# A change to a kernel

A Trainium2 kernel in raw Bass. Each change is traced through the code before it is run; then its result is given, and at the end why.

## The inputs

From the reference program:

~~~python
D_MODEL = 2048
BATCH = 1
SEQ = 256
DEPTH = 2
GRID_W = 64
CTX_LEN = 256
D_MIX = D_MODEL
SGU_WIDTH = D_MIX // 2
SGU_GROUPS = 8
SGU_GROUP_DIM = SGU_WIDTH // SGU_GROUPS
CHUNK = 128
ATTN_WIDTH = D_MIX - SGU_WIDTH
HEAD_DIM = 128
N_Q_HEADS = ATTN_WIDTH // HEAD_DIM
N_KV_HEADS = 2
KV_WIDTH = N_KV_HEADS * HEAD_DIM
Q_BLOCK = 128
ROPE_THETA = 10000.0
EPS = 1e-6
SPLIT_POINTS = (
    SGU_WIDTH,
    2 * SGU_WIDTH,
    3 * SGU_WIDTH,
    3 * SGU_WIDTH + ATTN_WIDTH,
    3 * SGU_WIDTH + ATTN_WIDTH + KV_WIDTH,
    3 * SGU_WIDTH + ATTN_WIDTH + 2 * KV_WIDTH,
)
KV_START = SPLIT_POINTS[3]
KV_END = SPLIT_POINTS[5]
D_IN = SPLIT_POINTS[5] + ATTN_WIDTH
CHUNK_2 = 64
N_EVEN = (DEPTH + 1) // 2
N_ODD = DEPTH // 2
ROPE_THETA_2 = 500000.0
NORM_EPS = 1e-5
A_HEADS = 8
A_HEAD_DIM = 128
A_ROPE_DIM = A_HEAD_DIM // 4
A_NOPE_DIM = A_HEAD_DIM - A_ROPE_DIM
A_V_DIM = 128
A_WIDTH = A_HEADS * A_V_DIM
A_Q_RANK = 512
A_KV_RANK = 256
IDX_HEADS = 16
IDX_DIM = 64
def setup_inputs(seed=0):
    out = dict(first_inputs(seed))
    for name, value in second_inputs(seed + 1).items():
        if name != "x":
            out[name + "_2"] = value
    return out
def setup_inputs(seed=0):
    import zlib
    import numpy as np
    out = dict(_drawn_inputs(seed))
    spreads = {}
    factors = {'ctx': 2.713,
     'norm_w': 3.719,
     'b_mod': 3.207,
     'b_sgu': 5.991,
     'v_norm_w': 7.041,
     'q_norm_w': 8.0,
     'k_norm_w': 8.0,
     'norm_xattn_2': 8.0,
     'norm_mem_2': 8.0,
     'final_norm_2': 23.643,
     'dsa_cq_norm_2': 3.555,
     'dsa_ckv_norm_2': 8.0,
     'dsa_kidx_norm_2': 3.547,
     'rwkv_w2_2': 3.675,
     'rwkv_a0_2': 3.6,
     'rwkv_k_k_2': 117.491,
     'rwkv_k_a_2': 17.704,
     'rwkv_ln_w_2': 25.082,
     'rwkv_ln_b_2': 28.987,
     's5_lam_re_2': 64.0,
     's5_lam_im_2': 22.176,
     's5_log_dt_2': 25.2,
     's5_b_re_2': 30.728,
     's5_b_im_2': 31.28,
     's5_c_re_2': 30.744,
     's5_c_im_2': 31.008,
     's5_b_glu_2': 200.0,
     'norm_ffn_2': 8.0,
     's5_w_glu_2': 38.224,
     'odd_w_in_2': 8.0,
     'odd_w_out_2': 8.0,
     's5_d_2': 8.0}
    for name, (base, spread) in spreads.items():
        noise = np.random.default_rng([zlib.crc32(name.encode()), seed]).standard_normal(out[name].shape)
        drawn = base * np.exp(spread * noise) if base else spread * noise
        out[name] = jnp.asarray(drawn.astype(out[name].dtype))
    for name, factor in factors.items():
        out[name] = (out[name] * factor).astype(out[name].dtype)
    return out
~~~

## The kernel

This version passes the check below. Parts that the changes do not touch are left out, as marked.

~~~python
from contextlib import ExitStack, contextmanager
from collections import defaultdict
import numpy as np
import concourse.bass as bass
from concourse import mybir
from concourse.alu_op_type import AluOpType as ALU
ACT = mybir.ActivationFunctionType
AX = mybir.AxisListType.X
F32 = mybir.dt.float32
F32R = mybir.dt.float32r
I32 = mybir.dt.int32
P = 128
# ... lines 13 to 16 left out
CH = 512
RING = 8
KS = 2
HD = 128
B1_COLS, B1_HALF = 5632, 1024
# ... lines 22 to 24 left out
RC = 32
# ... lines 26 to 39 left out
        self.e, self.sem, self.own = e, sem, own
# ... lines 41 to 43 left out
        return v if self.i is None or name not in self.slopes else self.i * self.slopes[name] + v
    def inc(self, ins, name=None):
        name = name or self.own
        ins.then_inc(self.sem(name), 1)
        self.cnt[name] += 1
        self.last = (name, self.cnt[name])
        return ins
    def sync(self):
        self.e.wait_ge(self.sem(self.last[0]), self.at(*self.last))
    def need(self, name, k=1):
        self.seen[name] += k
        self.e.wait_ge(self.sem(name), self.at(name, self.seen[name]))
    def flag(self, name):
        self.sync()
        self.e.nop().then_inc(self.sem(name), 1)
        self.cnt[name] += 1
    @contextmanager
    def loop(self, n, slopes):
        before = {k: self.cnt[k] + self.seen[k] for k in slopes}
# ... lines 63 to 78 left out
    def __init__(self, name, w, k, cols, tiles, owner, lead=0, split=True, unroll=False):
        self.name, self.w, self.tiles, self.owner, self.split = name, w, tiles, owner, split
# ... lines 81 to 106 left out
def two_blocks(nc, I, out, stop=None, dbg=None, dump=()):
    ctx = ExitStack()
    with ctx:
        sems = {}
        def sem(name):
            if name not in sems:
                sems[name] = ctx.enter_context(nc.semaphore(name))
            return sems[name]
# ... lines 115 to 132 left out
        rope = sb("rope", [P, 2, TT, HD])
# ... lines 134 to 140 left out
        qk_w = sb("qk_w", [P, 2, 2, HD])
# ... lines 142 to 149 left out
        stat = sb("stat", [P, 80])
        stat2 = sb("stat2", [P, 80])
        att_s = sb("att_s", [P, 16])
        stage = sb("stage", [P, 2, CH])
        prob = sb("prob", [P, 2, CH])
        prob_t = sb("prob_t", [P, 2, 4, P])
        cond = stage[:, 1, 0:2 * KT]
        angle = stage[:, 0, 0:256].rearrange("p (a b) -> p a b", b=64)
        trig = sb("trig", [P, 2, 48])
        mod_s = prob_t[:, :, :, :].rearrange("p a b c -> p a (b c)")
# ... lines 160 to 169 left out
        q_d = dram("q_d", (2 * SEQ, B1_HALF))
        def shaped(v, *shape):
            if len(shape) == 1:
                return v
            names = "abcd"[:len(shape)]
            return v.rearrange(f"p ({' '.join(names)}) -> p {' '.join(names)}", **dict(zip(names[1:], shape[1:])))
        def view(off, *shape):
            return shaped(big[:, off:off + int(np.prod(shape))], *shape)
        def pair(off, *shape):
            n = int(np.prod(shape))
            hi, lo = pairs[off, n]
            return Pair(shaped(hi[:, :], *shape), shaped(lo[:, :], *shape), view(off + n, *shape))
        x4_in = view(0, 4, D)
        x4_b1 = view(16384, 4, D)
        feat4 = pair(0, KT, 4 * P)
        xn4 = [[view(16384 + D * t, D) for t in range(4)],
               [view(24576 + D * t if t < 2 else 16384 + D * t, D) for t in range(4)]]
        mixes = [view(16384, 4, D), view(20480, 2, D)]
        vb = view(24576, 4, B1_HALF)
        qbs = [view(0, 4, B1_HALF), view(26624, 2, B1_HALF)]
        kvb = view(28672, 4, 512)
# ... lines 191 to 198 stand in the diff
        x4 = view(0, TT, D)
        feat = pair(4096, KT, SEQ)
        hid_t = pair(12288, FFN // 2 // P, SEQ)
        HID = [stage, prob]
        xn2 = view(16384, TT, D)
        memb = view(20480, TT, D)
        C1 = {"norm_w0": 0, "norm_w1": 16, "norm_mix0": 32, "norm_mix1": 48, "norm_xattn0": 64, "norm_xattn1": 80,
              "norm_mem0": 96, "norm_mem1": 112}
        C2 = {"norm_ffn0": 0, "norm_ffn1": 16, "s5_d": 32, "s5_b_glu": 48,
              "b_sgu0": 64, "b_sgu1": 72, "cq": 80}
        ROWS2 = 84
        CONSTS, ROWS = 15, 2 + len(C1) + len(C2)
        def col(name, n=KT):
            t, at = (cols1, C1[name]) if name in C1 else (cols2, C2[name])
            return t[:, at:at + n]
        def mod_col(layer, cond, part):
            at = ((layer * 2 + cond) * 2 + part) * KT
            return modc[:, at:at + KT]
        W = lambda name, i=None: I[name] if i is None else I[name][i]
# ... lines 218 to 226 left out
        for l in range(2):
# ... lines 228 to 239 left out
            g.append(Gemm(f"kv{l}", W("w_in", l), D, chunks(4096, 4608), 4, "act_free"))
            g.append(Gemm(f"zb{l}", W("w_in", l), D, chunks(4608, 5632), t, "act_free"))
            b1_items[l] += [("kv", g[-2], 0), ("zb", g[-1], 0, l)]
# ... lines 243 to 272 left out
        def b1_units(layer):
            units, mix = [], mixes[layer]
            for t in ([0, 1, 2, 3] if layer == 0 else [0, 1]):
                keys = [0, 1, 2, 3] if t < 2 else [2, 3]
                for h in range(8):
                    units.append(dict(
                        q=q_t[:, h, t * P:(t + 1) * P], k=k_t[:, h // 4, keys[0] * P:(keys[-1] + 1) * P],
                        v=[kvb[:, j, 256 + (h // 4) * HD:256 + (h // 4 + 1) * HD] for j in keys],
                        out=mix[:, t, B1_HALF + h * HD:B1_HALF + (h + 1) * HD], gated=True, bias=None))
# ... lines 282 to 288 left out
        def xat_units():
            return [dict(q=xa_qt[:, h, t * P:(t + 1) * P], k=xa_kt[:, h, :],
                         v=[xa_kv[:, j, 512 + h * HD:512 + (h + 1) * HD] for j in range(TT)],
                         out=xa_o[:, t, h * HD:(h + 1) * HD], gated=False, bias=None)
# ... lines 293 to 303 left out
        d_uk = view(6144, 2, 8, HD)
# ... lines 305 to 316 left out
        def dsa_units():
            return [dict(q=d_qt[:, h, t * P:(t + 1) * P], k=d_kt[:, h, :],
                         v=[d_v[:, j, h * HD:(h + 1) * HD] for j in range(TT)],
                         out=ya[:, t, h * HD:(h + 1) * HD], gated=False, bias=d_bias[:, t, :])
# ... lines 321 to 344 left out
        w_o = stage
# ... lines 346 to 366 left out
        def _(sp):
# ... lines 368 to 370 left out
            def load(g, w_cols, s, slot):
                kt = g.chunk_slots()[s]
                src = g.w[s * KS * P:(s * KS + kt) * P, :].rearrange("(q p) n -> p q n", p=P)
                n0, width = w_cols
                sp.dma_start(ring[:, slot, 1, 0:kt, 0:width], src[:, :, bass.ds(n0, width)]) \
# ... lines 376 to 420 left out
        def _(pool):
            L = Eng(pool, sem, "pool_step")
            def dma(dst, src, name):
                with nc.allow_non_contiguous_dma(reason="small constant"):
                    pool.dma_start(dst, src).then_inc(sem(name), 16)
            def row(src, n):
                return src.rearrange("(o n) -> o n", o=1).to_broadcast([P, n])
# ... lines 428 to 435 left out
            dma(invf[:, :], row(I["const_invf"], 24), "consts")
            dma(frame[:, :], row(I["start_frame_2"], 1), "consts")
            for l in range(2):
                dma(qk_w[:, l, 0], row(I["q_norm_w"][l], HD), "consts")
                dma(qk_w[:, l, 1], row(I["k_norm_w"][l], HD), "consts")
            dma(x4_in[:, 0:2], I["x"][0].rearrange("(t p) d -> p t d", p=P), "x_in")
            dma(x4_in[:, 2:4], I["ctx"][0].rearrange("(t p) d -> p t d", p=P), "x_in")
            for l in range(2):
                if f"b1_{l}" not in stages:
                    continue
                if l == 0:
                    for n, item in enumerate(b1_items[0]):
                        if item[0] == "mod" and MODS[item[1]][1] >= 8:
                            ml, mc = MODS[item[1]]
                            L.need("gate_chunk")
                            for j in range(4):
                                dma(g_d[ml, j][:, (mc - 8) * CH:(mc - 7) * CH], mod_s[32 * j:32 * j + 2, item[1] % 2], f"g_out{item[1] % 2}")
                        if item[0] == "in" and item[2] >= 6:
                            c = item[2] - 6
# ... lines 455 to 471 stand in the diff
                    L.need("mix_turned")
                    dma(x4_b1[:, 0:2], I["x"][0].rearrange("(t p) d -> p t d", p=P), "gate_in")
                    dma(x4_b1[:, 2:4], I["ctx"][0].rearrange("(t p) d -> p t d", p=P), "gate_in")
            if "even" in stages:
                L.need("x_norm_even")
                dma(x_d.rearrange("(t p) d -> p t d", p=P), x4_b1[:, 0:2], "x_out")
                pool.wait_ge(sem("x_out"), 16)
                L.need("even_h")
                dma(d_ckw, row(I["dsa_ckv_norm_2"][0], 256), "dsa_in")
                dma(d_kiw, row(I["dsa_kidx_norm_2"][0], 64), "dsa_in")
                L.need("uk_zero")
                for rt in range(2):
                    dma(d_uk[:, rt, :, 32:128], I["dsa_w_uk_2"][0][rt * P:(rt + 1) * P], "dsa_in")
                L.need("dsa_done")
                L.need("shift_zero")
                for t in range(TT):
                    dma(w_sh[1:P, t], hb[0:P - 1, t, A_COLS:], "shift_in")
                dma(w_sh[0:1, 1], hb[P - 1:P, 0, A_COLS:], "shift_in")
                for j, name in enumerate(("w0", "a0", "k_k", "k_a")):
                    dma(w_row[:, j], row(I[f"rwkv_{name}_2"][0], B_W), "rwkv_in")
                dma(w_row[:, 4], row(I["rwkv_r_k_2"][0].rearrange("h d -> (h d)"), B_W), "rwkv_in")
                dma(w_w2[0:64, 0], I["rwkv_w2_2"][0], "rwkv_in")
                dma(w_w2[0:64, 1], I["rwkv_a2_2"][0], "rwkv_in")
                for half, (c0, cw) in enumerate(((0, 2048), (2048, 1312))):
                    dma(w_mu[half], row(I["rwkv_mu_2"][0, c0:c0 + cw], cw), "mu_in")
                    if half == 0:
                        L.need("mu_used")
                for t in range(TT):
                    L.need("arbk_ready")
# ... lines 501 to 504 left out
                L.need("rows_done")
                dma(w_g2a[:, 0], I["rwkv_g2_2"][0, 0:P], "g2_in")
                dma(w_g2a[0:32, 1], I["rwkv_g2_2"][0, P:160], "g2_in")
                for c in range(NRC):
                    L.need("a_ready")
# ... lines 510 to 515 left out
                L.need("solved")
# ... lines 517 to 529 left out
                for c in range(NRC):
                    L.need("o_ready")
# ... lines 532 to 540 left out
                dma(w_ln[:, 0], row(I["rwkv_ln_w_2"][0], B_W), "o_in")
                dma(w_ln[:, 1], row(I["rwkv_ln_b_2"][0], B_W), "o_in")
                L.need("rwkv_done")
                dma(x4, x_d.rearrange("(t p) d -> p t d", p=P), "x_back")
            for l in range(2):
                if l == 1 and "odd" in stages:
                    L.need("lr_free")
                    for s, d in ((I["s5_lam_re_2"], s_lr[0:64, 0]), (I["s5_lam_im_2"], s_lr[0:64, 1])):
                        dma(d, s[0].rearrange("(r g) p -> r (g p)", g=2), "lam_in")
                    dma(s_ld, row(I["s5_log_dt_2"][0], P), "lam_in")
                    L.need("s5_free")
# ... lines 552 to 555 left out
                    L.need("x_norm_odd")
                    dma(x_d.rearrange("(t p) d -> p t d", p=P), x4, "x_out")
                    pool.wait_ge(sem("x_out"), 32)
                    L.need("s5_done")
                    dma(x4, x_d.rearrange("(t p) d -> p t d", p=P), "x_back")
                if f"xat{l}" in stages:
                    L.need("mem_free")
                    dma(memb, I["mem_2"][0].rearrange("(t p) d -> p t d", p=P), "mem_in")
            if "final" in stages:
                L.need("fin_free")
                dma(view(8192, D), row(I["final_norm_2"], D), "fin_in")
                for t in range(TT):
                    L.need("y_ready")
# ... lines 569 to 571 left out
        def _(pe):
# ... lines 573 to 660 left out
            def turn(blocks, freed="tp_free"):
# ... lines 662 to 667 left out
                for j, b in enumerate(blocks):
# ... lines 669 to 679 left out
            def attend(units):
                n = len(units)
                score_at, turned = {}, {}
                for i in range(n + 2):
# ... lines 684 to 688 left out
                    if 0 <= i - 1 < n:
# ... lines 690 to 695 left out
                        turned[i - 1] = turn([prob[:, (i - 1) % 2, j * P:(j + 1) * P] for j in range(len(u["v"]))], "prob_turned")
                    if i >= 2:
# ... lines 698 to 700 left out
                        for j, v in enumerate(u["v"]):
                            mm = pe.matmul(bank[:, 0:HD], prob_t[:, (i - 2) % 2, j, :], v,
# ... lines 703 to 708 left out
            def project(item):
                if item[0] == "rows":
# ... lines 711 to 713 left out
                kind, n = item[0:2]
# ... lines 715 to 720 left out
                        bank = begin("dve_free")
                        for k in range(4):
                            mm = pe.matmul(bank[:, 2 * k:2 * k + 2], mod_s[:, n % 2, k * P:(k + 1) * P], sel[:, :],
                                           start=True, stop=True)
                        E.inc(mm, "cols_full")
                else:
                    gemm(n, feat_lhs(feat4))
            if "load" in stages:
                pe.wait_ge(sem("cond_in"), 48)
                turn([rows_c[0:32, :]])
            if "mod" in stages:
                E.need("silu_ready")
                for item in mod_items:
                    project(item)
            def block1(l):
                g_out = gemms[f"b1_{l}"][-1]
                mix, qb = mixes[l], qbs[l]
                turn_all(lambda t: xn4[l][t], 4, D)
                E.need("feat_ready")
# ... lines 740 to 746 stand in the diff
                for t in range(tiles):
                    E.need("vn_ready")
                    for half in range(2):
                        bank = begin("dve_free")
                        for j in range(4):
                            g = half * 4 + j
                            mm = pe.matmul(bank[:, j * P:(j + 1) * P], sgu_t[:, g, :], vb[:, t, g * P:(g + 1) * P],
                                           start=True, stop=True)
                        E.inc(mm, "unit_full")
                for t in range(4):
                    E.need("qk_ready")
                    if t < tiles:
                        for h in (0, 4):
                            turn([qb[:, t, (h + j) * HD:(h + j + 1) * HD] for j in range(4)])
                    turn([kvb[:, t, j * HD:(j + 1) * HD] for j in range(2)])
                E.need("qkt_ready")
                attend(b1_units(l))
                turn_all(lambda t: mix[:, t, :], tiles, D)
                pe.wait_ge(sem("g8_in"), 16 * (l + 1))
# ... lines 766 to 771 left out
                gemm(g_out, feat_lhs(feat4))
            def even():
                g_in, g_uq, g_qi, g_uv, g_out = gemms["even"]
# ... lines 775 to 813 left out
                gemm(g_out, feat_lhs(feat_e))
            def rwkv():
# ... lines 816 to 860 left out
                ts = [slice(0, RC), slice(64, 64 + RC)]
# ... lines 862 to 870 left out
                for c in range(NRC):
# ... lines 872 to 877 left out
                    heads("dve_free", lambda hp, o: state(hp, o, 0) + [(w_G[c % 2][ts[o], hp, 0, :], kbv[ts[o], 1, hp, :])])
                    E.need("z_ready")
                    heads("dve_free", lambda hp, o: [(w_tt[ts[o], c * 8 + hp, :], w_z[ts[o], hp * 64:hp * 64 + 64])], at=RC)
# ... lines 881 to 931 left out
            def odd():
                g_in, g_glu, g_out = gemms["odd"]
# ... lines 934 to 949 left out
                for b in range(NB + 1):
                    if b < NB:
                        ts = slice(b * S5_STEP, (b + 1) * S5_STEP)
                        for k0 in range(0, KT, per_bank // 2):
                            banks = [begin("act_free") for _ in range(4)]
                            for j in range(4):
                                rows = slice(32 * j, 32 * j + 32)
                                for n in range(per_bank):
                                    k, ri = k0 + n // 2, n % 2
                                    mm = pe.matmul(banks[j][:, n * S5_STEP:(n + 1) * S5_STEP],
                                                   s_B[rows, k, ri, :], s_ut[rows, k, ts], start=True, stop=True)
# ... lines 961 to 981 left out
                gemm(g_out, feat_lhs(s_zs))
# ... lines 983 to 997 left out
        def _(act):
# ... lines 999 to 1046 left out
            def evac(g, fn, **kw):
                def empty(c, i):
                    n0, width = g.cols[c][0] - g.cols[0][0], g.cols[c][1]
                    if not isinstance(i, int):
                        n0 = i * (g.body * CH) + n0
                    for t in range(g.tiles):
                        fn(c, bass.ds(n0, width), t, take("gemm_full")[:, 0:width])
                    if g.name[:2] == "up" and c:
                        hi_parts(TT, CH, lambda t, k, n: hidden(c - 1, i, g.body, t))
                stream(g, empty, **kw)
            def hidden(c, i, body, t):
                at = 4 * c if isinstance(i, int) else i * (4 * body) + 4 * c
                return hid_t.at_reg(at, 4, slice(t * P, (t + 1) * P))
            def hi_parts(tiles, width, dst):
                if isinstance(dst, Pair):
                    d = dst
                    dst = lambda t, k, n: d.at(k, n, slice(t * P, (t + 1) * P))
                for t in range(tiles):
                    for k in range(0, width // P, 4):
                        d_ = dst(t, k, min(4, width // P - k))
                        E.need("raw_ready")
                        E.inc(f(d_.hi, d_.raw, ACT.Copy), "hi_ready")
            def copy_to(dst):
                return lambda c, cs, t, bank: E.inc(f(dst[:, t, cs], bank, ACT.Copy), "act_free")
            def square_sums(src, junk, tiles, eps_col):
                for t in range(tiles):
# ... lines 1073 to 1081 stand in the diff
                for i in range(n + 2):
                    if i < n:
                        u, s = units[i], i % 2
                        E.need("nmax_ready")
                        nk = u["k"].shape[-1]
                        if u["bias"] is None:
                            bank = take("score_full")
                            E.inc(f(prob[:, s, 0:nk], bank[:, 0:nk], ACT.Exp, bias=att_s[:, s:s + 1], scale=HD ** -0.5,
                                    accum_out=att_s[:, 2 + s:3 + s]), "act_free")
                        else:
                            skip("score_full", 1)
                            E.inc(f(prob[:, s, 0:nk], prob[:, s, 0:nk], ACT.Exp, bias=att_s[:, s:s + 1],
                                    accum_out=att_s[:, 2 + s:3 + s]), "p_ready")
                    if 0 <= i - 1 < n:
                        w = len(units[i - 1]["v"]) * P
                        bank, count = prob_turns[turn_n]
                        turn_n += 1
                        act.wait_ge(sem("tp_full"), count)
                        if i >= 3:
                            E.need("pv_full")
                        E.inc(f(prob_t[:, (i - 1) % 2].rearrange("p k t -> p (k t)")[:, 0:w], tp[bank][:, 0:w], ACT.Copy), "prob_turned")
# ... lines 1103 to 1126 left out
            def project(item, to_mix=None):
                if item[0] == "rows":
                    return
                kind, n = item[0:2]
                if kind == "mod":
                    def keep(c, cs, t, bank):
                        if n >= 2:
# ... lines 1134 to 1136 left out
                            else:
                                E.need(f"g_out{n % 2}", 64)
# ... lines 1139 to 1149 left out
                elif kind == "in":
                    evac(n, lambda c, cs, t, bank: to_mix(item[2] + c, cs, t, bank), unroll=True)
                elif kind == "kv":
                    E.need("za_used", 2)
                    evac(n, lambda c, cs, t, bank: E.inc(f(kvb[:, t], bank, ACT.Copy), "act_free"))
                else:
                    evac(n, lambda c, cs, t, bank: E.inc(
                        f(mixes[item[3]][:, t, B1_HALF + c * CH:B1_HALF + (c + 1) * CH], bank, ACT.Silu), "act_free"))
            if "mod" in stages:
                for item in mod_items:
                    project(item)
            def block1(l):
                g_out = gemms[f"b1_{l}"][-1]
                mix, qb, tiles = mixes[l], qbs[l], g_out.tiles
# ... lines 1164 to 1171 left out
                n_q = [0]
                def to_mix(c, cs, t, bank):
                    n0 = c * CH
                    if c < 2:
                        E.inc(f(mix[:, t, n0:n0 + CH], bank, ACT.Gelu_apprx_tanh), "act_free")
                    elif c < 4:
                        E.inc(f(vb[:, t, n0 - 1024:n0 - 1024 + CH], bank, ACT.Gelu_apprx_tanh), "act_free")
                    elif c < 6:
                        if za[0] >= 2:
                            E.need("za_used")
                        E.inc(f(stage[:, za[0] % 2], bank, ACT.Silu), "act_free")
                        E.flag("za_ready")
                        za[0] += 1
                    elif l == 0:
                        if n_q[0] >= 2:
                            E.need(f"q_out{n_q[0] % 2}", 16)
                        E.inc(f(prob[:, n_q[0] % 2], bank, ACT.Copy), "act_free")
                        E.flag("q_chunk")
                        n_q[0] += 1
                    else:
# ... lines 1192 to 1199 stand in the diff
                skip("unit_full", 8)
                stream(g_out)
            def even():
                g_in, g_uq, g_qi, g_uv, g_out = gemms["even"]
                E.need("x_ready")
                square_sums(lambda t: x4_b1[:, t], lambda t: xn_e[:, t], TT, 1)
                hi_parts(TT, D, feat_e)
                def to_hb(c, cs, t, bank):
                    if c == 7 and t == 1:
                        E.need("x_out", 16)
                    E.inc(f(hb[:, t, cs], bank, ACT.Copy), "act_free")
                evac(g_in, to_hb)
                E.flag("even_h")
                root(6)
                evac(g_uq, lambda c, cs, t, bank: E.inc(f(d_q[:, t, c * CH:(c + 1) * CH], bank, ACT.Copy), "act_free"))
                evac(g_qi, lambda c, cs, t, bank: E.inc(f(d_qi[:, t, c * CH:(c + 1) * CH], bank, ACT.Copy), "act_free"))
                evac(g_uv, lambda c, cs, t, bank: E.inc(f(d_v[:, t, c * CH:(c + 1) * CH], bank, ACT.Copy), "act_free"))
                E.flag("dsa_proj")
                for h in range(8):
                    E.inc(f(d_kt[:, h, :], take("unit_full")[:, 0:SEQ], ACT.Copy), "act_free")
# ... lines 1220 to 1223 left out
                slots = [stage[:, 0], stage[:, 1], prob[:, 0], prob[:, 1]]
# ... lines 1225 to 1232 left out
                for t in range(TT):
# ... lines 1234 to 1242 left out
                    root(B_H)
# ... lines 1244 to 1261 left out
                for c in range(NRC):
# ... lines 1263 to 1266 left out
                    for o in range(2):
                        ts = slice(64 * o, 64 * o + RC)
                        E.inc(f(w_o[ts, c % 2], banks[o][ts, :], ACT.Copy), "act_free")
                    E.flag("o_ready")
                root(2 * B_H)
                hi_parts(TT, D, feat_e)
                stream(g_out)
# ... lines 1274 to 1301 left out
            def odd():
                g_in, g_glu, g_out = gemms["odd"]
# ... lines 1304 to 1316 left out
                for b in range(NB + 1):
# ... lines 1318 to 1326 left out
                    if b:
                        ts = slice((b - 1) * S5_STEP, b * S5_STEP)
                        for h, k0 in enumerate(range(0, KT, per_bank)):
                            skip("unit_full", 1)
                            E.need("y_ready_s5")
                            E.inc(f(s_ut[:, k0:k0 + per_bank, ts], stage[:, h].rearrange("p (k t) -> p k t", t=S5_STEP),
# ... lines 1333 to 1344 left out
                stream(g_out)
# ... lines 1346 to 1363 left out
        def _(dve):
            E = Eng(dve, sem, "dve_step")
# ... lines 1366 to 1380 left out
            def tt(out, a, b, op, name=None):
                return E.inc(dve.tensor_tensor(out, a, b, op), name)
            def ts(out, a, s1, s2, op0, op1=None, name=None):
                ins = dve.tensor_scalar(out, a, s1, s2, op0, op1) if op1 is not None else dve.tensor_scalar(out, a, s1, s2, op0)
                return E.inc(ins, name)
            def stt(out, a, s, b, op0, op1, name=None):
                return E.inc(dve.scalar_tensor_tensor(out=out, in0=a, scalar=s, in1=b, op0=op0, op1=op1), name)
            def along(v, n):
                return v.unsqueeze(2).to_broadcast([v.shape[0], v.shape[1], n])
            def over(v, k):
                return v.unsqueeze(1).to_broadcast([v.shape[0], k, v.shape[1]])
            def blocks(v, d):
                return v.rearrange("p (h d) -> p h d", d=d)
            def norm(src, dst, tiles, name="src_ready"):
                E.need("sd_ready")
                E.inc(dve.reciprocal(stat2[:, 0:tiles], stat2[:, 0:tiles]))
                E.sync()
                for t in range(tiles):
                    ts(dst(t), src(t), stat2[:, t:t + 1], None, ALU.mult, name=name)
# ... lines 1400 to 1434 left out
            def turn_split(dst, tiles, width, scale=None, shift=None):
                todo = []
                for t in range(tiles):
                    for k in range(0, width // P, 4):
# ... lines 1439 to 1443 left out
                        else:
                            tt(d.raw, bank, along(scale(t)[:, k:k + n], P), ALU.mult, "dve_step" if shift else "raw_ready")
                        if shift is not None:
                            E.sync()
                            tt(d.raw, d.raw, along(shift(t)[:, k:k + n], P), ALU.add, "raw_ready")
# ... lines 1449 to 1453 left out
            def turn_evac(dst, tiles, width, scale=None, shift=None):
                for t in range(tiles):
                    for k in range(0, width // P, 4):
# ... lines 1457 to 1461 left out
                        else:
                            tt(d, bank, along(scale(t)[:, k:k + n], P), ALU.mult, "tp_free")
                        if shift is not None:
                            E.sync()
                            tt(d, d, along(shift(t)[:, k:k + n], P), ALU.add)
# ... lines 1467 to 1476 left out
            def means(out, src, heads, d, sq):
                tt(sq, src, src, ALU.mult)
                E.sync()
                E.inc(dve.tensor_reduce(out, blocks(sq, d), AX, ALU.add))
            def attend(units):
                nonlocal g_n, t_n
                n = len(units)
                for i in range(n + 2):
                    if i < n:
                        u, s = units[i], i % 2
                        nk = u["k"].shape[-1]
                        if u["bias"] is None:
# ... lines 1489 to 1493 left out
                            ts(att_s[:, s:s + 1], att_s[:, 4 + s:5 + s], -HD ** -0.5, None, ALU.mult, name="nmax_ready")
                        else:
                            bank = take("score_full")
                            stt(prob[:, s, 0:nk], bank[:, 0:nk], HD ** -0.5, u["bias"], ALU.mult, ALU.add, "dve_free")
                            E.sync()
                            E.inc(dve.tensor_reduce(att_s[:, 4 + s:5 + s], prob[:, s, 0:nk], AX, ALU.max))
                            E.sync()
                            ts(att_s[:, s:s + 1], att_s[:, 4 + s:5 + s], -1.0, None, ALU.mult, name="nmax_ready")
                    if 0 <= i - 1 < n:
                        E.need("tp_full")
                        t_n += 1
                        E.inc(dve.reciprocal(att_s[:, 8 + (i - 1) % 4:9 + (i - 1) % 4], att_s[:, 2 + (i - 1) % 2:3 + (i - 1) % 2]))
                    if i >= 2:
# ... lines 1507 to 1509 left out
                        if u["gated"]:
                            stt(u["out"], bank[:, 0:HD], att_s[:, r:r + 1], u["out"], ALU.mult, ALU.mult, "dve_free")
                        else:
                            ts(u["out"], bank[:, 0:HD], att_s[:, r:r + 1], None, ALU.mult, name="dve_free")
                E.sync()
            def wrap(ang, r, rc):
# ... lines 1516 to 1518 left out
                ts(rc, ang, 1.0 / TWO_PI, magic, ALU.mult, ALU.add)
                E.sync()
                ts(rc, rc, -magic, None, ALU.add)
# ... lines 1522 to 1527 left out
                ts(rc, r, TWO_PI / 4, TWO_PI / 2, ALU.add, ALU.is_gt)
                E.sync()
                ts(rc, rc, -TWO_PI, TWO_PI / 4, ALU.mult, ALU.add)
# ... lines 1531 to 1533 left out
                for v in (r, rc):
                    ts(v, v, top, -top, ALU.min, ALU.max)
            if "load" in stages:
# ... lines 1537 to 1545 left out
                E.inc(dve.tensor_copy(stat[:, 0:TT], posi[:, :]))
                E.sync()
                for t in range(TT):
                    ts(angle[:, 2, 24 * t:24 * t + 24], invf[:, :], stat[:, t:t + 1], None, ALU.mult)
# ... lines 1550 to 1553 left out
            def project(item, hook=None):
                nonlocal t_n
                if item[0] == "rows":
# ... lines 1557 to 1562 left out
                kind, n = item[0:2]
# ... lines 1564 to 1576 left out
                            tt(at, bank[:, :, z], cols3[:, 32 * l + 4 * c:32 * l + 4 * c + 4], ALU.add, "dve_free" if z else None)
                        if part:
                            E.sync()
                            for z in range(2):
                                at = mod_col(l, z, part)[:, k0:k0 + 4]
                                stt(at, at, 1.0, col(f"norm_w{l}")[:, k0:k0 + 4], ALU.add, ALU.mult)
                        E.sync()
                else:
                    stream(n, hook, unroll=True)
            if "mod" in stages:
                for item in mod_items:
                    project(item)
            def block1(l):
                g_out = gemms[f"b1_{l}"][-1]
                tiles = g_out.tiles
                mix, qb = mixes[l], qbs[l]
                norm(lambda t: (x4_b1 if l else x4_in)[:, t], lambda t: xn4[l][t], 4)
                turn_split(feat4, 4, D, lambda t: mod_col(l, t // 2, 1), lambda t: mod_col(l, t // 2, 0))
                def gate_u(c, i):
                    for t in range(tiles if c in (4, 5) else 0):
# ... lines 1597 to 1629 stand in the diff
                        for j in range(4):
                            g = half * 4 + j
                            m = mix[:, t, g * P:(g + 1) * P]
                            stt(m, bank[:, j * P:(j + 1) * P], col(f"b_sgu{l}", 8)[:, g:g + 1], m, ALU.add, ALU.mult,
                                "dve_free" if j == 3 else None)
                for t in range(4):
                    k = blocks(kvb[:, t, 0:256], HD)
                    parts = [(k, 2, stat2[:, 64 + t * 2:66 + t * 2], 1)]
                    if t < tiles:
                        parts.append((blocks(qb[:, t], HD), 8, stat2[:, 32 + t * 8:40 + t * 8], 0))
                    for v, n, r, w in parts:
                        tt(v, v, along(r, HD), ALU.mult)
                        E.sync()
                        tt(v, v, over(qk_w[:, l, w], n), ALU.mult)
                        E.sync()
                        if t < TT:
                            rot = sq[:, 0:n * HD]
                            for a in range(2):
                                half = lambda z, x: z.rearrange("p h (r a d) -> p h r a d", r=2, a=2)[:, :, :, x, :]
                                sin = rope[:, 1, t].rearrange("p (r a d) -> p r a d", r=2, a=2)[:, :, a, :]
                                for hh in range(2):
                                    pick = lambda z, x: z.rearrange("p h (r a d) -> p h r a d", r=2, a=2)[:, :, hh, x, :]
                                    tt(pick(blocks(rot, HD), a), pick(v, 1 - a), over(sin[:, hh], n), ALU.mult)
                            E.sync()
                            tt(v, v, over(rope[:, 0, t], n), ALU.mult)
                            E.sync()
                            tt(v, v, blocks(rot, HD), ALU.add)
                            E.sync()
# ... lines 1658 to 1679 left out
                def add_gated(c, i):
                    for t in range(tiles):
                        bank = take("gemm_full")
                        cs = slice(c * CH, (c + 1) * CH)
                        tt(stage[:, t % 2], bank[:, :], gate[:, t // 2, cs], ALU.mult, "dve_free")
                        E.sync()
                        tt(x4_b1[:, t, cs], x4_b1[:, t, cs], stage[:, t % 2], ALU.add)
                stream(g_out, add_gated, unroll=True)
# ... lines 1688 to 1698 left out
            def even():
                g_in, g_uq, g_qi, g_uv, g_out = gemms["even"]
# ... lines 1701 to 1709 left out
                for t in range(TT):
                    for j, (c0, cw) in enumerate(((0, 512), (512, 256), (800, 64))):
# ... lines 1712 to 1714 left out
                        s = stat[:, 3 * t + j:3 * t + j + 1]
                        E.inc(dve.tensor_reduce(s, d_tmp[:, 0:cw], AX, ALU.add))
                        E.sync()
                        ts(s, s, 1.0 / cw, 1e-5, ALU.mult, ALU.add)
                E.flag("ms_ready")
                E.need("sd_ready")
                E.inc(dve.reciprocal(stat2[:, 0:6], stat2[:, 0:6]))
# ... lines 1722 to 1724 left out
                for t in range(TT):
                    for j, (c0, cw) in enumerate(((0, 512), (512, 256), (800, 64))):
                        v = hb[:, t, c0:c0 + cw]
                        dst = v if j < 2 else d_kid[:, t, 0:64]
                        ts(dst, v, stat2[:, 3 * t + j:3 * t + j + 1], None, ALU.mult)
# ... lines 1730 to 1732 left out
                    ts(hb[:, t, 864:880], hb[:, t, 864:880], 0.25 * 0.125, None, ALU.mult)
# ... lines 1734 to 1740 left out
                for t in range(TT):
                    cs = slice(t * P, (t + 1) * P)
                    sq = lambda b, n: b[:, 0:n * P].rearrange("p (k t) -> p k t", t=P)
                    tt(d_cqt[:, :, cs], sq(turned(), 4), along(col("cq", 4), P), ALU.mult, "tp_free")
                    E.inc(dve.tensor_copy(d_ckt[:, :, cs], sq(turned(), 2)), "tp_free")
# ... lines 1746 to 1754 left out
                for t in range(TT):
                    q = blocks(d_q[:, t], HD)
                    rotate(q[:, :, 0:16], q[:, :, 16:32], trig[:, t, 0:16], trig[:, t, 24:40], d_tmp, 8, 16)
                    q = blocks(d_qi[:, t], 64)
# ... lines 1759 to 1765 left out
                slots = [stage[:, 0], stage[:, 1], prob[:, 0], prob[:, 1]]
                for t in range(TT):
                    score = d_score[:, t]
                    for hp in range(8):
                        E.need("rl_ready")
                        r = slots[(t * 8 + hp) % 4]
                        for o in range(2):
# ... lines 1773 to 1775 left out
                            if h == 0:
                                ts(score, r[:, 0:SEQ], w, None, ALU.mult)
# ... lines 1778 to 1792 left out
                    ts(d_bias[:, t], work, TAKEN, None, ALU.is_equal)
                    E.sync()
                    ts(d_bias[:, t], d_bias[:, t], -1.0, 1e30, ALU.add, ALU.mult)
# ... lines 1796 to 1802 left out
                residual(g_out)
            def rwkv():
# ... lines 1805 to 1820 left out
                for t in range(TT):
# ... lines 1822 to 1836 left out
                    means(stat[:, 0:B_H], T1, B_H, B_D, T2)
                    E.sync()
                    ts(stat[:, 0:B_H], stat[:, 0:B_H], 1e-24, None, ALU.max, name="ms_ready")
                    E.need("sd_ready")
                    E.inc(dve.reciprocal(stat2[:, 0:B_H], stat2[:, 0:B_H]))
                    E.sync()
                    tt(blocks(T1, B_D), blocks(T1, B_D), along(stat2[:, 0:B_H], B_D), ALU.mult)
# ... lines 1844 to 1851 left out
                    E.inc(dve.tensor_reduce(w_bon[:, t], blocks(T2, B_D), AX, ALU.add))
# ... lines 1853 to 1879 left out
                for c in range(NRC):
                    if c >= 2:
                        E.need(f"a_out{c % 2}", 32)
                    for o in range(2):
                        rs = slice(64 * o, 64 * o + RC)
                        bank = take("unit_full")
                        tt(blocks(w_a[rs, c % 2], RC), blocks(bank[rs, 0:8 * RC], RC), strict(o, 8), ALU.mult, "dve_free")
# ... lines 1887 to 1901 left out
                def within(c):
# ... lines 1903 to 1907 left out
                    for o in range(2):
                        bank = take("unit_full")[us[o], 0:8 * RC]
                        tt(G[us[o], :, 1, :], blocks(bank, RC), over(mask32[us[o], RC:], 8), ALU.mult, "dve_free")
                    E.flag("G_ready")
                within(0)
                for c in range(NRC):
# ... lines 1914 to 1916 left out
                    for o in range(2):
                        ts(w_kbv[c % 2][us[o], 1].rearrange("p h d -> p (h d)"), take("unit_full")[us[o], :], -1.0, None,
                           ALU.mult, name="dve_free")
                    E.flag("u_ready")
                    if c < NRC - 1:
# ... lines 1922 to 1931 left out
                        tt(new, new, along(w_pc[:, :, c], B_D), ALU.mult)
# ... lines 1933 to 1936 left out
                for t in range(TT):
                    o = hb[:, t, R0:R0 + B_W]
                    m = stat[:, t * B_H:(t + 1) * B_H]
                    E.inc(dve.tensor_reduce(m, blocks(o, B_D), AX, ALU.add))
                    E.sync()
                    ts(m, m, 1.0 / B_D, None, ALU.mult)
                    E.sync()
                    tt(blocks(o, B_D), blocks(o, B_D), along(m, B_D), ALU.subtract)
                    E.sync()
                    means(m, o, B_H, B_D, w_t[:, 0])
                    E.sync()
                    ts(m, m, 1.0 / B_D, 64e-5, ALU.mult, ALU.add)
                    E.sync()
                E.flag("ms_ready")
                E.need("sd_ready")
                E.inc(dve.reciprocal(stat2[:, 0:2 * B_H], stat2[:, 0:2 * B_H]))
                E.sync()
                for t in range(TT):
                    o, g, v = (hb[:, t, x:x + B_W] for x in (R0, K0, V0))
                    tt(blocks(w_t[:, 0], B_D), blocks(v, B_D), along(w_bon[:, t], B_D), ALU.mult)
                    tt(blocks(o, B_D), blocks(o, B_D), along(stat2[:, t * B_H:(t + 1) * B_H], B_D), ALU.mult)
# ... lines 1958 to 2009 left out
            def odd():
                g_in, g_glu, g_out = gemms["odd"]
# ... lines 2012 to 2024 left out
                ts(lam(0), lam(0), -1e-4, None, ALU.min)
# ... lines 2026 to 2039 left out
                ts(lam(9), lam(7), -1.0, None, ALU.add)
                E.sync()
                E.inc(dve.reciprocal(lam(10), lam(10)))
# ... lines 2043 to 2055 left out
                ts(s_l2[:, 1, 1], lam(8), -1.0, None, ALU.mult)
                E.sync()
                E.need("s5_in", 64)
                t1, t2 = (x[:, :, :].rearrange("p a b -> p (a b)").rearrange("p (r i) -> p r i", i=16) for x in (stage, prob))
                for ri in range(2):
                    E.inc(dve.memset(s_be[ri], 0.0))
                    tt(t1, (s_br, s_bi)[ri], along(lam(2), 16), ALU.mult)
                    tt(t2, (s_bi, s_br)[ri], along(lam(5), 16), ALU.mult)
# ... lines 2064 to 2068 left out
                for ri in range(2):
                    for g in range(2):
                        ts(s_ce[ri][:, :, g, :], s_cn[ri], gmask[:, g:g + 1], -1.0 if ri else 1.0, ALU.mult, ALU.mult)
# ... lines 2072 to 2091 left out
                        dve.wait_ge(sem("dve_step"), E.at("dve_step", E.cnt["dve_step"] - 1))
                        tt(re_im[:, :, :, k], both, s_l2[:, :, :, k], ALU.mult)
                    for k in halves:
                        dve.wait_ge(sem("dve_step"), E.at("dve_step", E.cnt["dve_step"] - 1))
                        tt(h[:, :, k], h[:, :, k], re_im[:, 0, :, k], ALU.add)
                    for k in halves:
                        dve.wait_ge(sem("dve_step"), E.at("dve_step", E.cnt["dve_step"] - 1))
# ... lines 2099 to 2104 left out
                for b in range(NB + 1):
# ... lines 2106 to 2112 left out
                    if b:
                        ts_ = slice((b - 1) * S5_STEP, b * S5_STEP)
                        for h, k0 in enumerate(range(0, KT, per_bank)):
                            y = stage[:, h].rearrange("p (k t) -> p k t", t=S5_STEP)
# ... lines 2117 to 2119 left out
                            tt(y, s_ut[:, ks, ts_], along(col("s5_d")[:, ks], S5_STEP), ALU.mult)
# ... lines 2121 to 2135 left out
                for t in range(TT):
                    for k in range(0, KT, 4):
                        bank = turned()[:, :].rearrange("p (k t) -> p k t", t=P)
                        tt(s_pre[:, k:k + 4, t * P:(t + 1) * P], bank, along(col("s5_b_glu")[:, k:k + 4], P), ALU.add, "tp_free")
# ... lines 2140 to 2148 left out
                residual(g_out)
# ... lines 2150 to 2170 left out
_INS = ["x", "c", "ctx", "c_ctx", "norm_w", "w_mod", "b_mod", "w_in", "w_sgu", "b_sgu", "v_norm_w", "q_norm_w",
# ... lines 2172 to 2212 left out
~~~

## The check

Each version is built for the chip and then run in the instruction-level simulator with its race detector on. The run must end, and the outputs must be finite and agree with the reference within bounds. A version can fail by a data race, a semaphore race, a deadlock, NaN or inf, wrong values, a read of memory that it has not written, or a refusal by the build. The simulator fills memory that was never written with NaN and refuses most reads of bytes that still belong to an earlier tile. The race detector takes semaphore waits and drains, with what follows from them, as order. Queue order serves between TensorE's matmuls and transposes, except in the row-tile case below; on another engine it does not order a compute instruction's write after an earlier compute instruction's read, whatever the distance. It also counts as data races, when nothing orders them, two engines on one PSUM bank and 32-partition quadrant, reads included; two matmuls from different row tiles of one tiling mode into one bank and quadrant; and two Pool instructions in which different Q7 cores both read or both write the same 16 partitions, the cores being counted from each operand's start partition. A wait on an engine's compute instruction covers its earlier compute instructions. Most reads of SBUF or PSUM bytes last written under another tensor's name are refused, padding included.

## Change 1, to the kernel above

~~~diff
--- before.py
+++ after.py
@@ -191,8 +191,8 @@
         q_t = view(8192, 8, 4 * P)
         k_t = view(12288, 2, 4 * P)
         sgu_t = view(13312, 8, P)
-        sgu_raw = view(14336, 8, P)
-        vnw_row = view(15360, B1_HALF)
+        sgu_raw = stage[:, :, :].rearrange("p a b -> p (a b)").rearrange("p (g q) -> p g q", q=P)
+        vnw_row = prob_t[:, :, :, :].rearrange("p a b c -> p (a b c)")
         gate = view(24576, 2, D)
         gate_b = view(28672, D)
         rows1, rows2, rows3, rows_c = (view(24576 + i * P, P) for i in range(4))
@@ -455,17 +455,18 @@
                             for t in range(4):
                                 L.need("q_chunk")
                                 dma(q_d[t * P:(t + 1) * P, c * CH:(c + 1) * CH], prob[:, t % 2], f"q_out{t % 2}")
-                L.need("proj_done")
+                L.need("stage_free")
+                dma(sgu_raw, I["w_sgu"][l].rearrange("g p q -> p g q"), "sgu_in")
                 if l == 0:
+                    for j in range(2):
+                        pool.wait_ge(sem(f"g_out{j}"), 16 * 4 * 4)
+                dma(vnw_row, row(I["v_norm_w"][l].rearrange("g d -> (g d)"), B1_HALF), "vnw_in")
+                if l == 0:
+                    L.need("proj_done")
                     for j in range(2):
                         pool.wait_ge(sem(f"q_out{j}"), 16 * 4)
                     dma(qbs[0], q_d.rearrange("(t p) d -> p t d", p=P), "q_in")
-                dma(vnw_row, row(I["v_norm_w"][l].rearrange("g d -> (g d)"), B1_HALF), "sgu_in")
-                dma(sgu_raw, I["w_sgu"][l].rearrange("g p q -> p g q"), "sgu_in")
                 L.need("att_done")
-                if l == 0:
-                    for j in range(2):
-                        pool.wait_ge(sem(f"g_out{j}"), 16 * 4 * 4)
                 dma(gate[0:8, 0], g_d[l].rearrange("j c d -> (j c) d"), "g8_in")
                 dma(gate_b, row(I["b_mod"][l, 2 * D:3 * D], D), "gate_in")
                 if l == 0:
@@ -740,7 +741,7 @@
                 for item in b1_items[l]:
                     project(item)
                 tiles = g_out.tiles
-                pe.wait_ge(sem("sgu_in"), 32 * (l + 1))
+                pe.wait_ge(sem("sgu_in"), 16 * (l + 1))
                 for g in (0, 4):
                     turn([sgu_raw[:, g + j, :] for j in range(4)])
                 E.need("sgu_t_ready")
@@ -1073,9 +1074,9 @@
                     E.inc(f(junk(t), src(t), ACT.Square, accum_out=stat[:, t:t + 1]))
                 E.sync()
                 E.inc(f(stat2[:, 0:tiles], stat[:, 0:tiles], ACT.Sqrt, bias=eps[:, eps_col:eps_col + 1], scale=1.0 / D), "sd_ready")
-            def root(n):
+            def root(n, n0=0):
                 E.need("ms_ready")
-                E.inc(f(stat2[:, 0:n], stat[:, 0:n], ACT.Sqrt), "sd_ready")
+                E.inc(f(stat2[:, n0:n], stat[:, n0:n], ACT.Sqrt), "sd_ready")
             def attend(units):
                 nonlocal g_n, turn_n
                 n = len(units)
@@ -1192,8 +1193,10 @@
                         E.inc(f(qb[:, t, n0 - 3072:n0 - 3072 + CH], bank, ACT.Copy), "act_free")
                 for item in b1_items[l]:
                     project(item, to_mix)
+                    if item[0] == "kv":
+                        root(8 * tiles)
                 E.flag("proj_done")
-                root(72)
+                root(72, 32)
                 skip("unit_full", 2 * g_out.tiles)
                 attend(b1_units(l))
                 hi_parts(tiles, D, feat4)
@@ -1597,33 +1600,51 @@
                         E.need("za_ready")
                         m = mix[:, t, (c - 4) * CH:(c - 3) * CH]
                         tt(m, m, stage[:, ((c - 4) * tiles + t) % 2], ALU.mult, "za_used")
+                    if c == 5:
+                        E.sync()
+                        for t in range(tiles):
+                            means(stat[:, t * 8:t * 8 + 8], vb[:, t], 8, HD, stage[:, :, :].rearrange("p a b -> p (a b)"))
+                            E.sync()
+                        ts(stat[:, 0:8 * tiles], stat[:, 0:8 * tiles], 1.0 / HD, 1e-6, ALU.mult, ALU.add, "ms_ready")
+                        E.flag("stage_free")
+                def norm_v():
+                    E.need("sd_ready")
+                    E.inc(dve.reciprocal(stat2[:, 0:8 * tiles], stat2[:, 0:8 * tiles]))
+                    E.sync()
+                    for t in range(tiles):
+                        v = blocks(vb[:, t], HD)
+                        tt(v, v, along(stat2[:, t * 8:t * 8 + 8], HD), ALU.mult)
+                    E.need("vnw_in", 16)
+                    E.sync()
+                    for t in range(tiles):
+                        tt(vb[:, t], vb[:, t], vnw_row, ALU.mult, "vn_ready")
+                def means_q():
+                    for t in range(tiles):
+                        means(stat[:, 32 + t * 8:40 + t * 8], qb[:, t], 8, HD, sq)
+                        E.sync()
+                sq = prob[:, :, :].rearrange("p a b -> p (a b)")
                 for item in b1_items[l]:
                     project(item, (lambda c, i: gate_u(item[2] + c, i)) if item[0] == "in" else None)
+                    if item[0] == "kv":
+                        norm_v()
+                        if l == 0:
+                            for j in range(2):
+                                dve.wait_ge(sem(f"q_out{j}"), 16 * 4)
+                        for t in range(4):
+                            means(stat[:, 64 + t * 2:66 + t * 2], kvb[:, t, 0:256], 2, HD, sq[:, 0:256])
+                            E.sync()
+                        if l:
+                            means_q()
                 E.need("proj_done")
                 if l == 0:
                     E.need("q_in", 16)
-                sq = prob[:, :, :].rearrange("p a b -> p (a b)")
-                for t in range(4):
-                    if t < tiles:
-                        means(stat[:, t * 8:t * 8 + 8], vb[:, t], 8, HD, sq)
-                        E.sync()
-                        means(stat[:, 32 + t * 8:40 + t * 8], qb[:, t], 8, HD, sq)
-                        E.sync()
-                    means(stat[:, 64 + t * 2:66 + t * 2], kvb[:, t, 0:256], 2, HD, sq[:, 0:256])
-                    E.sync()
-                ts(stat[:, 0:72], stat[:, 0:72], 1.0 / HD, 1e-6, ALU.mult, ALU.add, "ms_ready")
-                E.need("sd_ready")
-                E.inc(dve.reciprocal(stat2[:, 0:72], stat2[:, 0:72]))
-                E.need("sgu_in", 32)
-                E.sync()
-                for t in range(tiles):
-                    v = blocks(vb[:, t], HD)
-                    tt(v, v, along(stat2[:, t * 8:t * 8 + 8], HD), ALU.mult)
-                    E.sync()
-                    tt(vb[:, t], vb[:, t], vnw_row, ALU.mult, "vn_ready")
+                    means_q()
+                ts(stat[:, 32:72], stat[:, 32:72], 1.0 / HD, 1e-6, ALU.mult, ALU.add, "ms_ready")
                 for h in range(2):
                     E.inc(dve.tensor_copy(sgu_t[:, h * 4:h * 4 + 4], turned()[:, :].rearrange("p (k t) -> p k t", t=P)), "tp_free")
                 E.flag("sgu_t_ready")
+                E.need("sd_ready")
+                E.inc(dve.reciprocal(stat2[:, 32:72], stat2[:, 32:72]))
                 for t in range(tiles):
                     for half in range(2):
                         bank = take("unit_full")
~~~

### Trace

**Step 1. The hunks in order.**
- Views: `sgu_raw` moves from `big` 14336 onto `stage` (2·512 = 8·128 = 1024 columns). `vnw_row` moves from `big` 15360 onto `prob_t` (2·4·128 = 1024).
- Pool: it waits `stage_free`, loads `sgu_raw` on `sgu_in`, waits `g_out0/1` at 256 (l=0), and loads `vnw_row` on the new `vnw_in`. For l=0 it then waits `proj_done` and `q_out`, and loads `qbs[0]`.
- PE: the `sgu_in` wait becomes `16 * (l + 1)`.
- Act: `root(n, n0)`; `root(8 * tiles)` after the kv item, `root(72, 32)` after `proj_done`.
- DVE: v means in the `c == 5` hook, `norm_v` after kv, k means there too (q means also for l=1), q means later for l=0. The second reciprocal covers `stat2[:, 32:72]` and stands after `sgu_t_ready`.

**Step 2. Is `stage` free when DVE squares into it at c == 5?** With l=0, chunks 4 and 5 over 4 tiles give 8 `za_ready` flags, all needed by DVE before the `c == 5` block. `E.sync()` then waits the last `tt(m, m, stage...)`. Act's writes of `vb` (c 2, 3) precede those flags on Act, and `flag` begins with `self.sync()`. Each `means` is followed by `E.sync()`, so the next square does not overtake the reduce. `flag("stage_free")` waits the `ms_ready` instruction, which covers the last reduce. Pool's DMA into `stage` is therefore ordered.

**Step 3. Does anything write `stage` before PE reads `sgu_raw`?** Printed writers afterwards are `add_gated` only: zb goes to `mixes`, and the later squares go to `prob`. PE waits 16, then 32; one DMA per layer makes those exact. DVE's `turned()` copies wait for the transposes before `add_gated` can write.

**Step 4. Is `prob_t` free for `vnw_row`?** Gate chunks: columns 8..11 for two layers are 8 items, 4 per parity, 4 DMAs each, 4·4·16 = 256. The wait stands before the `vnw_row` DMA, and the later read of `g_d` is still behind it. PE's column matmuls also read `mod_s`; DVE collects their `cols_full`. The placement of mod items within `b1_items[0]` is left out, so the relation to `stage_free` and to kv cannot be finished here. At the other end, Act writes `prob_t` only inside `attend`, after `nmax_ready` from DVE, which follows the `vnw_row` reads.

**Step 5. Could `norm_v` deadlock?** DVE needs `sd_ready`; Act issues `root(8 * tiles)` after the kv evacuation, and its `ms_ready` came at c == 5. DVE then needs `vnw_in`; Pool needs the q chunks, `stage_free` and `g_out`, and no longer `proj_done` before that DMA. On the printed lines no cycle forms. `need("vnw_in", 16)` waits 16 and then 32, matching one DMA per layer.

**Step 6. Are the early k and q means ordered?** `sd_ready` comes from an Act instruction after the kv copies, so its wait covers `kvb`, and for l=1 `qb`. For l=0, `prob` was read by q DMAs: 2 chunks × 4 tiles = 8, 4 per parity, and DVE waits both at 64. For l=0 `qb` is squared only after `q_in`. The `sq` name is bound before its closures run.

**Step 7. Stat columns.** Layer 0: v 0..31, q 32..63, k 64..71. Layer 1: v 0..15, q 32..47, k 64..71; columns 48..63 hold older written values and are not used. Act reads 0..31 while DVE writes 64..71, which is disjoint. In `norm_v`, `E.sync()` follows the first reciprocal, and another stands between the two multiplies of `vb`. Both dependencies are closed.

**Step 8. Waits lost with the removed block.** The old code had `reciprocal(stat2[:, 0:72])`, then `E.need("sgu_in", 32)`, then `E.sync()`. The new code has
`E.need("sd_ready")`
`E.inc(dve.reciprocal(stat2[:, 32:72], stat2[:, 32:72]))`
followed at once by `for t in range(tiles)`. Which wait covers that reciprocal before its result is read? The consumer is the first `tt(v, v, along(r, HD), ALU.mult)` with `r = stat2[:, 64:66]`. The `E.sync()` in that loop comes after this read. The flag for `sgu_t_ready` synchronises before the reciprocal, so it does not cover it.

**Step 9. Can the unit loop give the order indirectly?** Its only printed waits are `take("unit_full")`. A PE unit whose `begin` waits for a `dve_free` made after the reciprocal would carry the order back.
- Layer 0: 4 tiles × 2 = 8 units. PSUM has 8 banks and `tp` holds some, so a late unit must reuse the bank of an early unit. That unit's freeing `stt` follows the reciprocal, so the chain probably closes.
- Layer 1: 2 tiles × 2 = 4 units. `odd` holds four banks from `begin` at once, so at least four rotate. Units 0..3 need only banks released by earlier work, nothing after the reciprocal. Their other inputs, `vn_ready` and `sgu_t_ready`, were both signalled before it.

In layer 1 the sequence is therefore reciprocal, 16 `stt` with four `unit_full` waits that do not depend on it, then the read of `stat2[:, 64:66]`. The q factors `stat2[:, 32:40]` are read only after syncs in the k part.

**Step 10. Does Vector queue order suffice?** The Trainium skill's VectorE page says the drain between Vector instructions does not make a same-engine read-after-write safe, and shows a per-partition statistic read stale with no wait. It also says one intervening op removed the staleness in that measurement, so 16 ops may give right values. The detector, however, takes waits and drains as order and grants queue order only to TensorE. The `take` body is left out, but its printed use is to await PE.

**Step 11. Operands.** The new transposes read SBUF, the DMAs write SBUF, and the 1024-column shapes agree. No build refusal appears.

**Step 12. Weighing.** The unseen item order in step 4 is only possible trouble. The missing wait after the second reciprocal is fixed in program order and stays open for layer 1 on every schedule. Values would likely be right, so the forecast is a reported data race on `stat2` between DVE's reciprocal and the k scaling. The remaining doubt is whether the detector excuses a distant Vector write-to-read.

Verdict before the run: it fails with a data race (chance of passing: 14 in 100).

### Result

The version failed with a data race.

~~~text
RaceCondition: Single-core race (core 0)
READ(stat2) without proper synchronization with prior op WRITE(stat2) which is DVE instruction #762, but this READ is only synchronized with DVE instructions through #761.
Prior Instruction I-24321 : DVE Reciprocal wait:S[sd_ready]>=6 out=[dt.float32@stat2_set+32:[[80, 128], [1, 40]]] in=[dt.float32@stat2_set+32:[[80, 128], [1, 40]]]  update:S[dve_step]++1
Current Instruction I-24342 : DVE TensorTensor out=[dt.float32@big_set+28672:[[30720, 128], [1, 256]]] in=[dt.float32@big_set+28672:[[30720, 128], [1, 256]], dt.float32@stat2_set+64:[[80, 128], [1, 2], [0, 128]]] op=AluOpType.mult  update:S[dve_step]++1
~~~

## Trying a fix

Steps 8 and 9 found this fault. DVE #762 is the `stat2[:, 32:72]` reciprocal; `sd_ready>=6` is layer 1's third such wait. The k scaling reads columns 64 and 65, covered only through #761. One `E.sync()` after the reciprocal supplies the missing wait.

~~~diff
--- before.py
+++ after.py
@@ -1646,4 +1646,5 @@
                 E.need("sd_ready")
                 E.inc(dve.reciprocal(stat2[:, 32:72], stat2[:, 32:72]))
+                E.sync()
                 for t in range(tiles):
                     for half in range(2):
~~~

The wait counts the reciprocal's own `dve_step` increment, so every later read of columns 32 to 71 follows it in both layers. It adds no increment and waits only for an instruction already issued, so no count shifts and no cycle forms. The first reciprocal already has its sync. What remains is a second fault behind this one, in layer 1's attention or later, where the moved `stage` and `prob_t` views are reused; the printed waits appear to cover those uses. Chance of passing: 90 in 100.

The patched version passed the check.

The run confirms that the added wait closes the reported race and that no second fault lay behind it in the simulator; the patched version was not run on a chip. The patch cures the fault and undoes no line of the change. It gives up only that the unit loop may begin while the reciprocal is still in flight. The same `E.sync()` after the unit loop, before `for t in range(4)`, is another place; no run tested it.

## Why change 1 failed

The deciding rule is the check's: outside TensorE, queue order is not order, so a Vector read needs a wait or a drain that orders it after its Vector writer, directly or through another engine. Before the change, the `E.sync()` behind `E.need("sgu_in", 32)` gave that wait. The Trainium skill's VectorE page also says the drain does not make such a read safe, but one intervening op removed the staleness. With sixteen here, a chip would likely read right values (not run).

The trace in hindsight. The forecast was right and for the real cause. Steps 8 and 9 decided it: the lost sync, then four layer 1 units that carry no order back. Step 7's "Act reads 0..31 while DVE writes 64..71" is wrong about timing: `norm_v` needs `sd_ready` before the k means, so Act's read has already ended, and the columns are disjoint in any case. Recounted: 2·2·4 = 16 `stt`, 4 waits, and 4·4·16 = 256 for `g_out`. The result settles the doubt whether a distant Vector write-to-read is excused: it is not. The report names layer 1, so step 9's "the chain probably closes" for layer 0 is likely right, though it rested on the left-out `begin` and on a guess at bank rotation. Step 4 rested on the unseen item order; the patched version keeps those lines and passes. Step 6 also assumed that order.

To carry over. When a Vector statistics block is split or moved, check for each of its writes that a wait or a drain, direct or through a chain over another engine, orders it before the first read of its result. Do this per layer, because a chain through reused banks may exist with eight units and not with four.
